# Ordering on the Scalar engine between the last expert's activation split and the previous expert's down products, in the epilogue after the expert loop

A Trainium2 kernel in raw Bass, reviewed for correctness before it was run.

## The reference

~~~python
import jax, jax.numpy as jnp
from jax import lax
import numpy as np
D_MODEL = 1024
BATCH = 1
SEQ = 512
DEPTH = 1
DEC_BATCH = 8
DEC_SEQ = 4
PAST_LEN = 4096
PAGE_SIZE = 128
MIX_WIDTH = D_MODEL
POOL_WIDTH = MIX_WIDTH // 2
POOL_WINDOWS = (2, 4, 8, 16)
POOL_GROUPS = len(POOL_WINDOWS)
POOL_GROUP_DIM = POOL_WIDTH // POOL_GROUPS
POOL_BUF = max(POOL_WINDOWS) - 1
SGU_WIDTH = MIX_WIDTH - POOL_WIDTH
SGU_HEADS = 4
SGU_HEAD_DIM = SGU_WIDTH // SGU_HEADS
CHUNK = 128
IN_WIDTH = POOL_WIDTH + 2 * SGU_WIDTH
N_EXPERTS = 32
TOP_K = 4
D_FF = D_MODEL
SWIGLU_LIMIT = 7.0
SWIGLU_ALPHA = 1.702
MOE_BLOCK = 128
PLE_DIM = 256
RMS_EPS = 1e-6
LN_EPS = 1e-5
kernel_name = "hybrid_pool_sgu_moe_decoder_step"
def rmsnorm(x, g):
    xf = x.astype(jnp.float32)
    y = xf * lax.rsqrt(jnp.mean(xf * xf, axis=-1, keepdims=True) + RMS_EPS)
    return (y * g.astype(jnp.float32)).astype(x.dtype)
def head_layernorm(v, g, b):
    vf = v.astype(jnp.float32)
    mu = jnp.mean(vf, axis=-1, keepdims=True)
    var = jnp.mean(jnp.square(vf - mu), axis=-1, keepdims=True)
    y = (vf - mu) * lax.rsqrt(var + LN_EPS) * g.astype(jnp.float32) + b.astype(jnp.float32)
    return y.astype(v.dtype)
def pool_mix(z, prefix, pos0, w_pool, pool_scale):
    B, L, _ = z.shape
    ext = jnp.concatenate([prefix.astype(z.dtype), z], axis=1)
    cs = jnp.cumsum(ext.astype(jnp.float32), axis=1)
    cs = jnp.pad(cs, ((0, 0), (1, 0), (0, 0)))
    pos = pos0 + jnp.arange(L)
    outs = []
    for g, w in enumerate(POOL_WINDOWS):
        cols = slice(g * POOL_GROUP_DIM, (g + 1) * POOL_GROUP_DIM)
        hi = cs[:, POOL_BUF + 1:POOL_BUF + 1 + L, cols]
        lo = cs[:, POOL_BUF + 1 - w:POOL_BUF + 1 - w + L, cols]
        cnt = jnp.minimum(w, pos + 1).astype(jnp.float32)[None, :, None]
        outs.append((hi - lo) / cnt)
    pooled = jnp.stack(outs, axis=2)
    diff = pooled - z.astype(jnp.float32).reshape(B, L, POOL_GROUPS, POOL_GROUP_DIM)
    y = jnp.einsum('blgc,gcd->blgd', diff.astype(z.dtype), w_pool) * pool_scale
    return y.reshape(B, L, POOL_WIDTH), ext[:, -POOL_BUF:]
def sgu_mix(v, w_s, b_s):
    B, L, H, dh = v.shape
    n_chunks = -(-L // CHUNK)
    pad = n_chunks * CHUNK - L
    vp = jnp.pad(v, ((0, 0), (0, pad), (0, 0), (0, 0))).reshape(B, n_chunks, CHUNK, H, dh)
    mask = jnp.tril(jnp.ones((CHUNK, CHUNK), dtype=bool))
    ws = jnp.where(mask[None], w_s, jnp.zeros_like(w_s))
    mixed = jnp.einsum('hij,bcjhd->bcihd', ws, vp) + b_s.T[None, None, :, :, None]
    return mixed.reshape(B, n_chunks * CHUNK, H, dh)[:, :L]
def mixer(h, pool_prefix, pos0, w_in, w_pool, pool_scale, sgu_ln_g, sgu_ln_b, sgu_w, sgu_b, w_out):
    B, L, _ = h.shape
    z = h @ w_in
    z_pool = z[..., :POOL_WIDTH]
    z_uv = jax.nn.gelu(z[..., POOL_WIDTH:], approximate=False)
    u = z_uv[..., :SGU_WIDTH].reshape(B, L, SGU_HEADS, SGU_HEAD_DIM)
    v = z_uv[..., SGU_WIDTH:].reshape(B, L, SGU_HEADS, SGU_HEAD_DIM)
    a_out, pool_buf = pool_mix(z_pool, pool_prefix, pos0, w_pool, pool_scale)
    v = head_layernorm(v, sgu_ln_g, sgu_ln_b)
    b_out = (u * sgu_mix(v, sgu_w, sgu_b)).reshape(B, L, SGU_WIDTH)
    mix = jnp.concatenate([a_out, b_out], axis=-1) @ w_out
    return mix, pool_buf, v.reshape(B, L, SGU_WIDTH)
def moe(h, w_router, b_router, w_up, b_up, w_down, b_down):
    B, L, D = h.shape
    T = B * L
    x = h.reshape(T, D)
    logits = (x @ w_router + b_router).astype(jnp.float32)
    top_logit, top_idx = lax.top_k(logits, TOP_K)
    top_w = jax.nn.softmax(top_logit, axis=-1).astype(x.dtype)
    A = T * TOP_K
    flat_e = top_idx.reshape(-1)
    flat_tok = jnp.arange(A) // TOP_K
    flat_w = top_w.reshape(-1)
    order = jnp.argsort(flat_e)
    sorted_e = flat_e[order]
    counts = jnp.bincount(flat_e, length=N_EXPERTS)
    padded = (counts + MOE_BLOCK - 1) // MOE_BLOCK * MOE_BLOCK
    pad_end = jnp.cumsum(padded)
    pad_start = pad_end - padded
    sort_start = jnp.cumsum(counts) - counts
    dest = pad_start[sorted_e] + (jnp.arange(A) - sort_start[sorted_e])
    n_blocks = -(-A // MOE_BLOCK) + N_EXPERTS
    n_slots = n_blocks * MOE_BLOCK
    slot_tok = jnp.full((n_slots,), T, dtype=jnp.int32).at[dest].set(flat_tok[order].astype(jnp.int32))
    slot_w = jnp.zeros((n_slots,), x.dtype).at[dest].set(flat_w[order])
    block_e = jnp.minimum(jnp.searchsorted(pad_end, jnp.arange(n_blocks) * MOE_BLOCK, side='right'),
                          N_EXPERTS - 1)
    x_pad = jnp.concatenate([x, jnp.zeros((1, D), x.dtype)], axis=0)
    xb = x_pad[slot_tok].reshape(n_blocks, MOE_BLOCK, D)
    def expert_block(args):
        xe, e = args
        gu = xe @ w_up[e] + b_up[e]
        glu = jnp.minimum(gu[:, :D_FF], SWIGLU_LIMIT)
        lin = jnp.clip(gu[:, D_FF:], -SWIGLU_LIMIT, SWIGLU_LIMIT)
        act = glu * jax.nn.sigmoid(SWIGLU_ALPHA * glu) * (lin + 1.0)
        return act @ w_down[e] + b_down[e]
    yb = lax.map(expert_block, (xb, block_e))
    y = jnp.zeros((T + 1, D), x.dtype).at[slot_tok].add(yb.reshape(n_slots, D) * slot_w[:, None])
    return y[:T].reshape(B, L, D)
def layer(x, p, pool_prefix, pos0, norm_mix, w_in, w_pool, pool_scale, sgu_ln_g, sgu_ln_b,
          sgu_w, sgu_b, w_out, norm_ffn, w_router, b_router, w_up, b_up, w_down, b_down,
          w_ple_gate, w_ple_proj):
    mix, pool_buf, v = mixer(rmsnorm(x, norm_mix), pool_prefix, pos0, w_in, w_pool, pool_scale,
                             sgu_ln_g, sgu_ln_b, sgu_w, sgu_b, w_out)
    x = x + mix
    x = x + moe(rmsnorm(x, norm_ffn), w_router, b_router, w_up, b_up, w_down, b_down)
    x = x + jax.nn.sigmoid(x @ w_ple_gate) * (p.astype(x.dtype) @ w_ple_proj)
    return x, pool_buf, v
def setup_inputs(seed: int = 0) -> dict:
    key = jax.random.key(seed)
    ks = jax.random.split(key, 32)
    f32 = jnp.float32
    nrm = lambda k, shape, scale: jax.random.normal(k, shape, f32) * scale
    return {
        "x_prompt": nrm(ks[0], (BATCH, SEQ, D_MODEL), 1.0),
        "x_sample": nrm(ks[1], (DEC_BATCH, DEC_SEQ, D_MODEL), 1.0),
        "state_pool": nrm(ks[2], (DEPTH, DEC_BATCH, POOL_BUF, POOL_WIDTH), 1.0),
        "p_prompt": nrm(ks[3], (DEPTH, BATCH, SEQ, PLE_DIM), 1.0),
        "p_sample": nrm(ks[4], (DEPTH, DEC_BATCH, DEC_SEQ, PLE_DIM), 1.0),
        "norm_mix": 1.0 + nrm(ks[5], (DEPTH, D_MODEL), 0.01),
        "w_in": nrm(ks[6], (DEPTH, D_MODEL, IN_WIDTH), D_MODEL ** -0.5),
        "w_pool": nrm(ks[7], (DEPTH, POOL_GROUPS, POOL_GROUP_DIM, POOL_GROUP_DIM), POOL_GROUP_DIM ** -0.5),
        "pool_scale": 1.0 + nrm(ks[8], (DEPTH, POOL_GROUPS, POOL_GROUP_DIM), 0.1),
        "sgu_ln_g": 1.0 + nrm(ks[9], (DEPTH, SGU_HEADS, SGU_HEAD_DIM), 0.01),
        "sgu_ln_b": nrm(ks[10], (DEPTH, SGU_HEADS, SGU_HEAD_DIM), 0.01),
        "sgu_w": nrm(ks[11], (DEPTH, SGU_HEADS, CHUNK, CHUNK), CHUNK ** -0.5),
        "sgu_b": 1.0 + nrm(ks[12], (DEPTH, SGU_HEADS, CHUNK), 0.1),
        "w_out": nrm(ks[13], (DEPTH, MIX_WIDTH, D_MODEL), MIX_WIDTH ** -0.5),
        "norm_ffn": 1.0 + nrm(ks[14], (DEPTH, D_MODEL), 0.01),
        "w_router": nrm(ks[15], (DEPTH, D_MODEL, N_EXPERTS), D_MODEL ** -0.5),
        "b_router": nrm(ks[16], (DEPTH, N_EXPERTS), 0.01),
        "w_up": nrm(ks[17], (DEPTH, N_EXPERTS, D_MODEL, 2 * D_FF), D_MODEL ** -0.5),
        "b_up": nrm(ks[18], (DEPTH, N_EXPERTS, 2 * D_FF), 0.01),
        "w_down": nrm(ks[19], (DEPTH, N_EXPERTS, D_FF, D_MODEL), D_FF ** -0.5),
        "b_down": nrm(ks[20], (DEPTH, N_EXPERTS, D_MODEL), 0.01),
        "w_ple_gate": nrm(ks[21], (DEPTH, D_MODEL, D_MODEL), D_MODEL ** -0.5),
        "w_ple_proj": nrm(ks[22], (DEPTH, PLE_DIM, D_MODEL), PLE_DIM ** -0.5),
        "norm_final": 1.0 + nrm(ks[23], (D_MODEL,), 0.01),
    }
def reference(x_prompt, x_sample, state_pool, p_prompt, p_sample, norm_mix, w_in, w_pool,
              pool_scale, sgu_ln_g, sgu_ln_b, sgu_w, sgu_b, w_out, norm_ffn, w_router, b_router,
              w_up, b_up, w_down, b_down, w_ple_gate, w_ple_proj, norm_final):
    xp, xs = x_prompt, x_sample
    zero_prefix = jnp.zeros((x_prompt.shape[0], POOL_BUF, POOL_WIDTH), x_prompt.dtype)
    pool_p, pool_s, v_s = [], [], []
    for i in range(DEPTH):
        lw = (norm_mix[i], w_in[i], w_pool[i], pool_scale[i], sgu_ln_g[i], sgu_ln_b[i], sgu_w[i],
              sgu_b[i], w_out[i], norm_ffn[i], w_router[i], b_router[i], w_up[i], b_up[i],
              w_down[i], b_down[i], w_ple_gate[i], w_ple_proj[i])
        xp, bp, _ = layer(xp, p_prompt[i], zero_prefix, 0, *lw)
        xs, bs, vs = layer(xs, p_sample[i], state_pool[i], PAST_LEN, *lw)
        pool_p.append(bp)
        pool_s.append(bs)
        v_s.append(vs)
    y_prompt = rmsnorm(xp, norm_final)
    y_sample = rmsnorm(xs, norm_final)
    new_pool_prompt = jnp.stack(pool_p, axis=0)
    new_pool_sample = jnp.stack(pool_s, axis=0)
    new_sgu_v_sample = jnp.stack(v_s, axis=0)
    return (y_prompt, y_sample, new_pool_prompt, new_pool_sample, new_sgu_v_sample)
_drawn_inputs = setup_inputs
def setup_inputs(seed=0):
    import zlib
    import numpy as np
    out = dict(_drawn_inputs(seed))
    spreads = {}
    factors = {'sgu_ln_g': 19.588,
     'sgu_ln_b': 65.024,
     'b_up': 8.0,
     'b_down': 59.875,
     'norm_final': 194.799,
     'norm_mix': 2.748,
     'norm_ffn': 10.959,
     'b_router': 8.0}
    for name, (base, spread) in spreads.items():
        noise = np.random.default_rng([zlib.crc32(name.encode()), seed]).standard_normal(out[name].shape)
        drawn = base * np.exp(spread * noise) if base else spread * noise
        out[name] = __import__('jax').numpy.asarray(drawn.astype(out[name].dtype))
    for name, factor in factors.items():
        out[name] = (out[name] * factor).astype(out[name].dtype)
    return out
~~~

## The kernel before

This version failed with a data race:

~~~text
RaceCondition: Single-core race (core 0)
WRITE(aT_hi) without proper synchronization with prior op READ(aT_hi) which is PE instruction #6151, but this WRITE is only synchronized with PE instructions through #6149.
Prior Instruction I-3725 :  PE Matmult out=[dt.float32@ps_set+2560:[[4096, 128], [1, 512]]] in=[dt.float32r@w_lo_set+2560:[[6144, 128], [1, 512]], dt.float32r@aT_hi_set+768:[[1024, 128], [1, 128]]] start_tensor_calc=False stop_tensor_calc=False tile_size=(128, 128) tile_position=(0, 0) 
Current Instruction I-1609 : ACT Activation wait:S[activation_transposed]>=R[Activation_tmp_1606] out=[dt.float32r@aT_hi_set:[[1024, 128], [1, 1024]]] in=[dt.float32@ps_set+3072:[[4096, 128], [1, 1024]], 0, 1, 0] func=ActivationFunctionType.Copy  update:S[aT_hi_ready]++1
~~~

Parts that the change does not touch are left out, as marked.

~~~python
from contextlib import ExitStack
import concourse.bass as bass
from concourse import mybir
F32 = mybir.dt.float32
F32R = mybir.dt.float32r
I32 = mybir.dt.int32
U32 = mybir.dt.uint32
ALU = mybir.AluOpType
ACT = mybir.ActivationFunctionType
AX = mybir.AxisListType
P = 128
RING = 6
SPLIT = 3
UP_CHUNKS = 8
DN_CHUNKS = 4
STEP_CHUNKS = UP_CHUNKS + DN_CHUNKS
POOL_LO = (4, 10)
FIRST_GATHER = 6
NO_ROW = 4096
def build(nc, x_prompt, x_sample, state_pool, p_prompt, p_sample, norm_mix, w_in, w_pool, pool_scale,
          sgu_ln_g, sgu_ln_b, sgu_w, sgu_b, w_out, norm_ffn, w_router, b_router, w_up, b_up, w_down,
          b_down, w_ple_gate, w_ple_proj, norm_final,
          y_prompt, y_sample, new_pool_prompt, new_pool_sample, new_sgu_v):
    SEQ, D = x_prompt.shape[1:]
    DB, DS = x_sample.shape[:2]
    NS = DB * DS
    T = SEQ + NS
    TT = SEQ // P + 1
    LAST = TT - 1
    NT = [P] * LAST + [NS]
    PW = state_pool.shape[3]
    PB = state_pool.shape[2]
    G = PW // P
    WINDOWS = (2, 4, 8, 16)
    KD = D // P
    IN = w_in.shape[2]
    SG = (IN - PW) // 2
    E = w_router.shape[2]
    FF = w_down.shape[2]
    TOPK = 4
    PD = w_ple_proj.shape[1]
    KP = PD // P
    OVER = T * TOPK // P - 1
    NBLK = E + OVER + 2
    LEAD = 16
    SB = LEAD + DS
    EXT = LEAD + SEQ + DB * SB
    NORM_EPS, LN_EPS = 1e-6, 1e-5
    LIMIT, ALPHA = 7.0, 1.702
    xn_dram = nc.dram_tensor("xn_rows", [T, D], F32, kind="Internal").ap()
    y4_dram = nc.dram_tensor("expert_rows", [T * TOPK, D], F32, kind="Internal").ap()
# ... lines 52 to 54 left out
    with ctx:
        def sb(name, shape, dt=F32, scope=ctx):
            return scope.enter_context(nc.sbuf_tensor(name, shape, dt))
        def sem(name):
            return ctx.enter_context(nc.semaphore(name))
# ... lines 60 to 215 left out
        HT = T // 2
        assert SEQ > HT
        STORES = 3 + DB
        YB = 2
        YK_SLOT = (4, 0)
        ps = ctx.enter_context(nc.psum_tensor("ps", [P, 8, 512], F32))
        START = [("xT", 0), ("v", 0), ("xT", 1), ("xT", 2), ("v", 1), ("xT", 3), ("xT", 4), ("v", 2), ("misc", 0), ("v", 3),
                 ("blockw", 0), ("v", 4)]
        assert TT == 5
        JOBS = [(name, "A" if name[0] in ("xT", "v") else "V") for name in START]
# ... lines 226 to 241 left out
        JOB = {name: n for n, (name, _) in enumerate(JOBS)}
        EMPTIED = {}
        for n, (name, who) in enumerate(JOBS):
            EMPTIED[name] = sum(w == who for _, w in JOBS[:n + 1])
        TOTAL = {who: sum(w == who for _, w in JOBS) for who in "AV"}
# ... lines 247 to 292 left out
        s_hused = sem("chunk_hi_used")
        s_lused = sem("chunk_lo_used")
        s_picks = sem("picks_ready")
        s_rowps = sem("slots_summed")
# ... lines 297 to 339 left out
        LOS = {"V": [sum(c % STEP_CHUNKS not in POOL_LO for c in range(s)) for s in range(2 * STEP_CHUNKS + 1)],
               "P": [sum(c % STEP_CHUNKS in POOL_LO for c in range(s)) for s in range(2 * STEP_CHUNKS + 1)]}
        PER = {"V": STEP_CHUNKS - len(POOL_LO), "P": len(POOL_LO)}
        def lo_by(s):
            return "P" if s % STEP_CHUNKS in POOL_LO else "V"
        def wait_lo(eng, J, s):
            who = lo_by(s)
            eng.wait_ge(s_lo[who], PER[who] * J + LOS[who][s] + 1)
        def wait_hi(eng, J, s):
            eng.wait_ge(s_hi, STEP_CHUNKS * J + s + 1)
        def wait_split_used(eng, used, J, s):
            if not (isinstance(J, int) and STEP_CHUNKS * J + s < SPLIT):
                eng.wait_ge(used, STEP_CHUNKS * J + s - SPLIT + 1)
        def wait_landed(eng, J, s):
            eng.wait_ge(ring[s % RING], 32 * J + 16 * (s // RING) + 16)
# ... lines 355 to 387 left out
        def _(sp):
# ... lines 389 to 422 left out
            def raw_free(J, s):
                if isinstance(J, int):
                    sp.wait_ge(s_job, JOB[("u", G - 1) if s in (RING - 2, RING - 1) else ("out", LAST)] + 1)
                    if STEP_CHUNKS * J + s >= RING:
                        wait_hi(sp, J, s - RING)
                        wait_lo(sp, J, s - RING)
                    return
                who = lo_by(s - RING)
                hi = sp.to_reg(J * STEP_CHUNKS + (s - RING + 1))
                lo = sp.to_reg(J * PER[who] + (LOS[who][s - RING] + 1))
                sp.wait_ge(s_job, JOB[("out", LAST)] + 1)
# ... lines 434 to 476 left out
            J = n_over + (E - 1)
            gate_v = w_ple_gate.rearrange("a (c j p) n -> (a c) p j n", p=P, j=2)
            for c in range(DN_CHUNKS):
                raw_free(J, STEP_CHUNKS + c)
                sp.dma_start(raw[:, c, :].rearrange("p (j n) -> p j n", j=2), gate_v[c]).then_inc(ring[c], 16)
            sp.wait_ge(s_atp, n_over + E)
# ... lines 483 to 501 left out
        def _(pool):
# ... lines 503 to 602 left out
            def lo_part(J, s):
                wait_split_used(pool, s_lused, J, s)
                wait_hi(pool, J, s)
                pool.tensor_tensor(w_lo[:, s % SPLIT, :], raw[:, s % RING, :], w_hi[:, s % SPLIT, :].bitcast(F32),
                                   ALU.subtract).then_inc(s_lo["P"], 1)
            def swish(u):
                pool.wait_ge(s_sig, u + 1)
                pool.tensor_tensor(sig[:], glu[:], sig[:], ALU.mult).then_inc(s_gs, 1)
            def step(J, scatters=True):
                for x in range(STEP_CHUNKS):
                    s = UP_CHUNKS + x
                    if x == 7:
                        gather(J + 2)
                        if scatters:
                            scatter(J - 1, 3)
                    if lo_by(s) == "P":
                        lo_part(J, s)
                swish(J + 1)
            gather(0)
            gather(1)
            for s in range(UP_CHUNKS):
                if lo_by(s) == "P":
                    lo_part(0, s)
            swish(0)
            step(0, scatters=False)
            step(1)
            with pool.Fori(2, E - 1) as J:
                step(J)
            n_over = pool.value_load(over_i[0:1, 0:1], min_val=0, max_val=OVER)
            with pool.If(n_over > 0):
                with pool.Fori(0, OVER) as b:
                    with pool.If(b < n_over):
                        step(b + (E - 1))
            for x in range(DN_CHUNKS):
                if lo_by(UP_CHUNKS + x) == "P":
                    lo_part(n_over + (E - 1), UP_CHUNKS + x)
            scatter(n_over + (E - 2), 2)
            scatter(n_over + (E - 1), 1)
            for t in range(TT):
                pool.wait_ge(s_var3, t + 1)
                pool.tensor_tensor(rstd3[:, t:t + 1], var3[:, t:t + 1], half_neg[:, 0:1], ALU.pow).then_inc(s_rstd3, 1)
        @block.scalar
        def _(act):
            act.dma_start(gain[:], norm_mix[0].partition_broadcast(P)).then_inc(ld["gain"], 16)
            def square1(t):
                act.wait_ge(s_x[t], 16)
                if t == LAST:
                    act.wait_ge(s_resid0, 1)
                if t >= 1:
                    act.wait_ge(s_sq, t)
                act.activation(junk[:], resid[:, t, :], ACT.Square, accum_out=sq1[:, t:t + 1]).then_inc(s_sq, 1)
            square1(0)
            for what, t in START:
                if what == "xT":
                    job_filled(act, ("xT", t))
                    act.activation(xT[:, :, t * P:(t + 1) * P],
                                   banks(("xT", t)).rearrange("p a (b n) -> p (a b) n", n=P),
                                   ACT.Copy).then_inc(s_emptied["A"], 1)
                    for ts in {0: (1, 2, 3), 1: (4,)}.get(t, ()):
                        square1(ts)
                elif what == "v":
                    job_filled(act, ("v", t))
                    act.activation(v_sb[0:NT[t], t, :], bank(("v", t))[0:NT[t], :], ACT.Gelu).then_inc(s_emptied["A"], 1)
                if (what, t) == ("xT", LAST):
                    act.wait_ge(ld["w_z"], 32)
                    for i, ks in enumerate(w_z_halves):
                        act.activation(w_z_hi[i][:], w_z_sb[:, ks, :], ACT.Copy).then_inc(s_wzh, 1)
                    for i in range(TT):
                        act.wait_ge(s_emptied["A"], EMPTIED[("xT", i)])
                        act.activation(xTh[:, :, i * P:i * P + NT[i]], xT[:, :, i * P:i * P + NT[i]], ACT.Copy).then_inc(s_xh, 1)
            act.wait_ge(ld["w_u"], 32)
            act.activation(w_u_hi[:], w_u_sb[:], ACT.Copy).then_inc(s_wuh, 1)
            act.wait_ge(s_ext0, 2)
            act.wait_ge(s_emptied["V"], EMPTIED[("misc", 0)])
            for g in range(G):
                name = ("z", g)
                job_filled(act, name)
                new = bank(name, 1)[:, SEQ - HT:HT]
                act.activation(ext[:, g, LEAD:LEAD + HT], bank(name)[:, 0:HT], ACT.Copy)
                act.activation(ext[:, g, LEAD + HT:LEAD + SEQ], bank(name, 1)[:, 0:SEQ - HT], ACT.Copy)
                act.activation(new_cols[:, g, :], new, ACT.Copy)
                act.activation(ext[:, g, LEAD + SEQ:].rearrange("p (b s) -> p b s", b=DB)[:, :, LEAD:],
                               new.rearrange("p (b s) -> p b s", b=DB), ACT.Copy).then_inc(s_emptied["A"], 1)
            job_filled(act, ("newpool", 0))
            act.activation(pool_rows[0:PB, :], bank(("newpool", 0))[0:PB, :], ACT.Copy).then_inc(s_achain, 1)
            act.activation(pool_rows_s[0:NS, :], bank(("newpool", 0), 1)[0:NS, :], ACT.Copy).then_inc(s_emptied["A"], 1)
            act.wait_ge(s_achain, 1)
            act.dma_start(new_pool_prompt[0, 0], pool_rows[0:PB, :]).then_inc(s_out, 16)
            act.wait_ge(s_emptied["A"], EMPTIED[("newpool", 0)])
            for b in range(DB):
                act.dma_start(new_pool_sample[0, b, PB - DS:PB, :], pool_rows_s[b * DS:(b + 1) * DS, :]).then_inc(s_out, 16)
            for g in range(G):
                name = ("u", g)
                job_filled(act, name)
                act.activation(uT[:, g, :].rearrange("p (b n) -> p b n", b=2), banks(name)[:, :, 0:HT],
                               ACT.Gelu).then_inc(s_emptied["A"], 1)
            act.wait_ge(s_v, TT)
            act.dma_start(new_sgu_v.rearrange("a b s c -> (a b s) c"), v_sb[0:NS, LAST, :]).then_inc(s_out, 16)
            act.wait_ge(s_mix, 2 * G)
            act.wait_ge(s_out, 16 * STORES)
            for i in range(2):
                act.dma_start(bias_raw[i * E:(i + 1) * E, 0:2 * FF], b_up[0]).then_inc(ld["bias"], 16)
                act.dma_start(bias_raw[i * E:(i + 1) * E, 2 * FF:], b_down[0]).then_inc(ld["bias"], 16)
            def square2(t):
                act.wait_ge(s_emptied["V"], EMPTIED[("out", t)])
                act.wait_ge(s_sq, TT + t)
                act.activation(junk[:], resid[:, t, :], ACT.Square, accum_out=sq2[:, t:t + 1]).then_inc(s_sq, 1)
            def bias_high():
                act.wait_ge(ld["bias"], 64)
                act.activation(bias_hl[0:2 * E, :], bias_raw[0:2 * E, :], ACT.Copy).then_inc(s_bias_hi, 1)
            def p_transposed(t):
                job_filled(act, ("pT", t))
                n = NT[t]
                act.activation(pT[:, :, t * P:t * P + n],
                               bank(("pT", t))[:, 0:KP * P].rearrange("p (k n) -> p k n", n=P)[:, :, 0:n],
                               ACT.Copy).then_inc(s_emptied["A"], 1)
            def ple_out(t):
                job_filled(act, ("ple", t))
                act.activation(ple[0:NT[t], t, :], banks(("ple", t))[0:NT[t]].rearrange("p a n -> p (a n)"),
                               ACT.Copy).then_inc(s_emptied["A"], 1)
            square2(0)
            for t in range(TT):
                if t + 1 < TT:
                    square2(t + 1)
                if t == 1:
                    bias_high()
                if t == LAST - 1:
                    for i in range(TT):
                        p_transposed(i)
                if t == LAST:
                    act.wait_ge(s_bias, 2)
                    ple_out(0)
                if t >= 2:
                    act.wait_ge(s_job, JOB[("logits", t - 2)] + 1)
                job_filled(act, ("h2T", t))
                act.activation(h2T[:, t % 2, :, :], banks(("h2T", t)).rearrange("p a (b n) -> p (a b) n", n=P),
                               ACT.Copy).then_inc(s_emptied["A"], 1)
            ple_out(1)
            def hi_part(J, s):
                wait_landed(act, J, s)
                wait_split_used(act, s_hused, J, s)
                if not (isinstance(J, int) and STEP_CHUNKS * J + s < SPLIT):
                    wait_lo(act, J, s - SPLIT)
                act.activation(w_hi[:, s % SPLIT, :], raw[:, s % RING, :], ACT.Copy).then_inc(s_hi, 1)
            for t in range(TT):
                act.wait_ge(s_xrow[t], 16)
            act.wait_ge(s_job, JOB[("logits", LAST)] + 1)
            hi_part(0, 0)
            hi_part(0, 1)
            for t in range(TT):
                act.wait_ge(s_top, t + 1)
                act.activation(exps[:, t, :], top8[:, t, 0:TOPK], ACT.Exp, bias=neg_max[:, t:t + 1],
                               accum_out=exp_sum[:, t:t + 1]).then_inc(s_exp, 1)
            ple_out(2)
            ple_out(3)
            def xT_high(u):
                act.wait_ge(s_xtp, u + 1)
                act.activation(xT_hi[:].rearrange("p k n -> p (k n)"), tp, ACT.Copy).then_inc(s_xhi, 1)
            def aT_high(u):
                act.wait_ge(s_atp, u + 1)
                act.activation(aT_hi[:].rearrange("p k n -> p (k n)"), tp, ACT.Copy).then_inc(s_ahi, 1)
            def sigmoid(u):
                act.wait_ge(s_glu, u + 1)
                act.activation(sig[:], glu[:], ACT.Sigmoid, scale=ALPHA).then_inc(s_sig, 1)
            def y_out(u, chunks):
                act.wait_ge(s_lused, chunks)
                if not (isinstance(u, int) and u == 0):
                    act.wait_ge(s_scat, 16 * u)
                act.activation(y_rows[:], dn, ACT.Copy).then_inc(s_y, 1)
            def step(J, first=False):
                for x in range(STEP_CHUNKS):
                    hi_part(J, UP_CHUNKS + x)
                    if x == 0 and first:
                        sigmoid(0)
                    if x == 2 and not first:
                        y_out(J - 1, STEP_CHUNKS * J + UP_CHUNKS)
                    if x == 4:
                        aT_high(J)
                    if x == 11:
                        sigmoid(J + 1)
                xT_high(J + 2)
            hi_part(0, 2)
            act.wait_ge(s_route, 1)
            xT_high(0)
            ple_out(LAST)
            for s in range(3, UP_CHUNKS):
                hi_part(0, s)
            act.wait_ge(s_lused, UP_CHUNKS)
            xT_high(1)
            step(0, first=True)
            step(1)
            with act.Fori(2, E - 1) as J:
                step(J)
            n_over = act.value_load(over_i[0:1, 0:1], min_val=0, max_val=OVER)
            with act.If(n_over > 0):
                with act.Fori(0, OVER) as b:
                    with act.If(b < n_over):
                        step(b + (E - 1))
            J = n_over + (E - 1)
            def gate_high(c):
                wait_landed(act, J, STEP_CHUNKS + c)
                act.activation(gate_hi[c][:].rearrange("p j n -> p (j n)"), raw[:, c, :], ACT.Copy).then_inc(s_ghi, 1)
            hi_part(J, UP_CHUNKS)
            hi_part(J, UP_CHUNKS + 1)
            aT_high(J)
            y_out(n_over + (E - 2), J * STEP_CHUNKS + UP_CHUNKS)
            hi_part(J, UP_CHUNKS + 2)
            hi_part(J, UP_CHUNKS + 3)
            act.wait_ge(s_act, n_over + E)
            act.wait_ge(s_xlo, n_over + (E + 1))
            gate_high(0)
            gate_high(1)
            y_out(J, J * STEP_CHUNKS + STEP_CHUNKS)
            gate_high(2)
            gate_high(3)
            act.wait_ge(s_glo, DN_CHUNKS)
            for t in range(TT):
                act.wait_ge(s_x2tp, t + 1)
                if t >= 2:
                    act.wait_ge(s_gmm, t - 1)
                act.activation(x2T_hi[:, t % 2, :, :].rearrange("p k n -> p (k n)"), ps[:, 4 + 2 * (t % 2):6 + 2 * (t % 2), :].rearrange("p a n -> p (a n)"),
                               ACT.Copy).then_inc(s_x2h, 1)
                if t >= 1:
                    tail_gate(act, t - 1)
            tail_gate(act, LAST)
        @block.tensor
        def _(pe):
            pe.wait_ge(s_ident, 1)
            def transposes(name, src):
                job_free(pe, name)
                for k in range(KD):
                    mm = pe.transpose(bank(name, k // 4)[:, (k % 4) * P:(k % 4 + 1) * P], src[:, k * P:(k + 1) * P], ident[:])
                mm.then_inc(s_job, 1)
            def project_v(t):
                name = ("v", t)
                job_free(pe, name)
                pe.wait_ge(s_emptied["A"], EMPTIED[("xT", t)])
                pe.wait_ge(ld["w_v"], 32)
                for k in range(KD):
                    mm = pe.matmul(bank(name), xT[:, k, t * P:(t + 1) * P], w_v_sb[:, k, :], start=(k == 0), stop=(k == KD - 1))
                mm.then_inc(s_job, 1)
            def misc():
                name = ("misc", 0)
                job_free(pe, name)
                pe.wait_ge(s_wpart, 1)
                pe.wait_ge(ld["state"], 32)
                for h in range(G):
                    pe.transpose(bank(name)[:, h * P:(h + 1) * P], sgu_w_sb[:, h, :], ident[:])
                n = DB * PB
                for g in range(G):
                    pe.transpose(bank(name, 1)[:, g * n:(g + 1) * n], state_sb[0:n, g * P:(g + 1) * P], ident[0:n, 0:n])
                pe.transpose(bank(name, 1)[:, G * n:G * n + G], scale4[:], ident[0:G, 0:G]).then_inc(s_job, 1)
            def block_weights():
                name = ("blockw", 0)
                job_free(pe, name)
                pe.wait_ge(s_chain, 1)
                pe.wait_ge(s_emptied["V"], EMPTIED[("misc", 0)])
                for h in range(G):
                    mm = pe.matmul(bank(name)[0:NS, h * DS:(h + 1) * DS], rep[0:DS, :], wsT[0:DS, h, 0:DS], start=True, stop=True)
                mm.then_inc(s_job, 1)
            for what, t in START:
                if what == "xT":
                    pe.wait_ge(s_xn, t + 1)
                    transposes(("xT", t), xn[:, t % 2, :])
                elif what == "v":
                    project_v(t)
                elif what == "misc":
                    misc()
                else:
                    block_weights()
            def project(name, w_hi_of, w_lo, g, x_low):
                job_free(pe, name)
                cols = slice(g * P, (g + 1) * P)
                for k in range(KD):
                    for b in range(2):
                        half = slice(b * HT, (b + 1) * HT)
                        pe.matmul(bank(name, b)[:, 0:HT], w_hi_of(k)[:, cols], xTh[:, k, half], start=(k == 0), stop=False,
                                  skip_group_check=True)
                        pe.matmul(bank(name, b)[:, 0:HT], w_lo[:, k, cols], xTh[:, k, half], start=False, stop=False,
                                  skip_group_check=True)
                for k in range(KD):
                    if x_low:
                        pe.wait_ge(s_xl, k + 1)
                    for b in range(2):
                        half = slice(b * HT, (b + 1) * HT)
                        mm = pe.matmul(bank(name, b)[:, 0:HT], w_hi_of(k)[:, cols], xTl[:, k, half], start=False,
                                       stop=(k == KD - 1), skip_group_check=True)
                mm.then_inc(s_job, 1)
            pe.wait_ge(s_wzh, 2)
            pe.wait_ge(s_wzl, 2)
            pe.wait_ge(s_xh, TT)
            for g in range(G):
                project(("z", g), lambda k: w_z_hi[k // (KD // 2)][:, k % (KD // 2)], w_z_lo, g, x_low=(g == 0))
            name = ("newpool", 0)
            job_free(pe, name)
            pe.wait_ge(s_emptied["A"], EMPTIED[("z", G - 1)])
            for g in range(G):
                pe.transpose(bank(name)[0:PB, g * P:(g + 1) * P], ext[:, g, LEAD + SEQ - PB:LEAD + SEQ], ident[:])
            for g in range(G):
                mm = pe.transpose(bank(name, 1)[0:NS, g * P:(g + 1) * P], new_cols[:, g, :], ident[:])
            mm.then_inc(s_job, 1)
            pe.wait_ge(s_wuh, 1)
            pe.wait_ge(s_wul, 1)
            pe.wait_ge(ld["pool_w"], 16)
            for g in range(G):
                project(("u", g), lambda k: w_u_hi[:, k], w_u_lo, g, x_low=False)
                name = ("pool", g)
                job_free(pe, name)
                pe.wait_ge(s_diff, g + 1)
                pe.matmul(bank(name), w_pool_sb[:, g, :], diff[:, 0:SEQ], start=True, stop=True)
                pe.matmul(bank(name, 1)[:, 0:NS], w_pool_sb[:, g, :], diff[:, SEQ:T], start=True, stop=True).then_inc(s_job, 1)
                name = ("gating", g)
                job_free(pe, name)
                pe.wait_ge(s_v, TT)
                pe.wait_ge(s_emptied["V"], EMPTIED[("blockw", 0)])
                for t in range(LAST):
                    pe.matmul(bank(name)[:, t * P:(t + 1) * P], v_sb[:, t, g * P:(g + 1) * P], wsT[:, g, :], start=True, stop=True)
                pe.matmul(bank(name, 1)[:, 0:NS], v_sb[0:NS, LAST, g * P:(g + 1) * P], block_w[0:NS, g, :],
                          start=True, stop=True).then_inc(s_job, 1)
            pe.wait_ge(ld["w_out"], 16)
            pe.wait_ge(ld["router"], 32)
            pe.wait_ge(s_const, 14)
            def embedding(t):
                name = ("ple", t)
                n = NT[t]
                job_free(pe, name)
                pe.wait_ge(s_emptied["A"], EMPTIED[("pT", t)])
                for b in range(2):
                    for k in range(KP):
                        mm = pe.matmul(bank(name, b)[0:n, :], pT[:, k, t * P:t * P + n], w_proj_sb[:, k, b * 512:(b + 1) * 512],
                                       start=(k == 0), stop=(k == KP - 1))
                mm.then_inc(s_job, 1)
            for i in range(TT + 2):
                if i < TT:
                    name = ("out", i)
                    n = NT[i]
                    job_free(pe, name)
                    for ks in w_z_halves:
                        for b in range(2):
                            for k in range(ks.start, ks.stop):
                                if i == 0 and b == 0:
                                    pe.wait_ge(s_mix, 2 * G - 1 if k < KD - 1 else 2 * G)
                                    if k == KD // 2:
                                        pe.wait_ge(ld["w_out2"], 16)
                                    if k == 3 * KD // 4:
                                        pe.wait_ge(ld["w_out3"], 16)
                                rows_k = ext[:, k, LEAD + i * P:LEAD + i * P + n] if k < G else uT[:, k - G, i * P:i * P + n]
                                w = (w_out_a, w_out_b)[k // (KD // 2)][:, k % (KD // 2), b * 512:(b + 1) * 512]
                                mm = pe.matmul(bank(name, b)[0:n, :], rows_k, w, start=(k == 0), stop=(k == KD - 1),
                                               skip_group_check=True)
                    mm.then_inc(s_job, 1)
                if i == LAST:
                    pe.wait_ge(ld["ple"], 16)
                    pe.wait_ge(ld["p"], 32)
                    for t in range(TT):
                        name = ("pT", t)
                        n = NT[t]
                        job_free(pe, name)
                        for k in range(KP):
                            mm = pe.transpose(bank(name)[:, k * P:k * P + n], p_sb[0:n, t, k * P:(k + 1) * P], ident[0:n, 0:n])
                        mm.then_inc(s_job, 1)
                if i == TT:
                    embedding(0)
                if 0 <= i - 1 < TT:
                    pe.wait_ge(s_xn, TT + i)
                    transposes(("h2T", i - 1), xn[:, (i - 1) % 2, :])
                if 0 <= i - 2 < TT:
                    t = i - 2
                    name = ("logits", t)
                    job_free(pe, name)
                    pe.wait_ge(s_emptied["A"], EMPTIED[("h2T", t)])
                    pe.matmul(bank(name)[:, 0:E], ones[0:1, :], b_router_sb[:], start=True, stop=False)
                    for k in range(KD):
                        mm = pe.matmul(bank(name)[:, 0:E], h2T[:, t % 2, k, :], w_router_sb[:, k, :], start=False, stop=(k == KD - 1))
                    mm.then_inc(s_job, 1)
            embedding(1)
            name = ("rank", 0)
            job_free(pe, name)
            pe.wait_ge(s_mask, TT)
            rk = bank(name)[:, 0:TT * E]
            pe.matmul(rk, before[:], mask[:].rearrange("p t e -> p (t e)"), start=True, stop=False)
            for t in range(LAST):
                n = LAST - t
                mm = pe.matmul(rk[:, (t + 1) * E:].rearrange("p (t e) -> p t e", e=E), ones[:],
                          mask[:, t:t + 1, :].to_broadcast([P, n, E]), start=False, stop=(t == LAST - 1))
            mm.then_inc(s_job, 1)
            name = ("count", 0)
            job_free(pe, name)
            for t in range(TT):
                mm = pe.matmul(bank(name)[:, 0:E], ones[:], mask[:, t, :], start=(t == 0), stop=(t == LAST))
            mm.then_inc(s_job, 1)
            name = ("slots", 0)
            job_free(pe, name)
            pe.wait_ge(s_picks, 1)
            for t in range(TT):
                mm = pe.matmul(bank(name)[:, 0:1], picks[:, t, :], tok_slot[:, 1, t:t + 1], start=(t == 0), stop=(t == LAST))
            mm.then_inc(s_job, 1)
            embedding(2)
            embedding(3)
            pe.wait_ge(s_emptied["A"], TOTAL["A"] - 1)
            pe.wait_ge(s_emptied["V"], TOTAL["V"])
            def slots(u):
                pe.wait_ge(s_picks, u + 1)
                pe.wait_ge(s_rows, u)
                if not (isinstance(u, int) and u <= 2):
# ... lines 1008 to 1038 left out
            def lo_products(J, s, out, parts, last):
                wait_lo(pe, J, s)
                for k, (xh, xl, base, width) in enumerate(parts):
                    for c in range(0, width, 512):
                        mm = pe.matmul(out[:, c:c + 512], xh, w_lo[:, s % SPLIT, base + c:base + c + 512],
                                       start=False, stop=last and k == len(parts) - 1, skip_group_check=True)
                mm.then_inc(s_lused, 1)
            def up_start(u):
                pe.wait_ge(s_xhi, u + 1)
# ... lines 1048 to 1116 left out
            J = n_over + (E - 1)
# ... lines 1118 to 1141 left out
        def _(dve):
# ... lines 1143 to 1300 left out
            def lo_part(J, s):
                wait_split_used(dve, s_lused, J, s)
                wait_hi(dve, J, s)
                dve.tensor_tensor(w_lo[:, s % SPLIT, :], raw[:, s % RING, :], w_hi[:, s % SPLIT, :].bitcast(F32),
# ... lines 1305 to 1351 left out
            LINKS = 5 + 2 + 1
# ... lines 1353 to 1388 left out
            def clamps(u, chunks):
                dve.wait_ge(s_lused, chunks)
                dve.tensor_scalar(glu[:], gu[:, 0:FF], LIMIT, None, ALU.min).then_inc(s_glu, 1)
                dve.tensor_scalar(lin[:], gu[:, FF:], LIMIT, -LIMIT, ALU.min, ALU.max).then_inc(s_lin, 1)
# ... lines 1393 to 1397 left out
            def step(J, first=False):
                moe["n"] = 0
                for x in range(STEP_CHUNKS):
                    s = UP_CHUNKS + x
                    if x == 1 and first:
# ... lines 1403 to 1412 left out
                    if x == 10:
                        clamps(J + 1, STEP_CHUNKS * J + 2 * UP_CHUNKS)
                activation(J + 1)
                bias_picks(J + 2)
# ... lines 1417 to 1461 left out
            J = n_over + (E - 1)
# ... lines 1463 to 1467 left out
            if lo_by(UP_CHUNKS + 3) == "V":
                lo_part(J, UP_CHUNKS + 3)
            dve.wait_ge(s_lused, n_over * STEP_CHUNKS + E * STEP_CHUNKS)
            for c in range(DN_CHUNKS):
                dve.wait_ge(s_ghi, c + 1)
# ... lines 1473 to 1521 left out
_INS = ["x_prompt", "x_sample", "state_pool", "p_prompt", "p_sample", "norm_mix", "w_in", "w_pool", "pool_scale",
        "sgu_ln_g", "sgu_ln_b", "sgu_w", "sgu_b", "w_out", "norm_ffn", "w_router", "b_router", "w_up", "b_up",
        "w_down", "b_down", "w_ple_gate", "w_ple_proj", "norm_final"]
_OUTS = [(1, 512, 1024), (8, 4, 1024), (1, 1, 15, 512), (1, 8, 15, 512), (1, 8, 4, 512)]
def kernel(**inputs):
# ... lines 1527 to 1532 left out
    for name in _INS:
        a = _np.ascontiguousarray(inputs[name])
        arrays[f"in_{name}_dram"] = a
        args.append(nc.dram_tensor(f"in_{name}_dram", a.shape, _mybir.dt.from_np(a.dtype), kind="ExternalInput").ap())
    for i, shape in enumerate(_OUTS):
        args.append(nc.dram_tensor(f"out_{i}_dram", shape, _mybir.dt.from_np(_np.dtype("float32")), kind="ExternalOutput").ap())
# ... lines 1539 to 1542 left out
~~~

## The change

The expert loop splits each transposed activation tile into a high and a low fp32r part, and the tensor engine multiplies both with split weights. In the epilogue the last expert's `aT_high(J)` is issued ahead of `y_out` for the expert before it. The change makes the Scalar engine wait until the tensor engine has counted off every weight chunk through the previous expert's down projection before it rewrites `aT_hi`. The rest of the epilogue schedule stays as it was.

~~~diff
--- before.py
+++ after.py
@@ -803,8 +803,9 @@
                 wait_landed(act, J, STEP_CHUNKS + c)
                 act.activation(gate_hi[c][:].rearrange("p j n -> p (j n)"), raw[:, c, :], ACT.Copy).then_inc(s_ghi, 1)
             hi_part(J, UP_CHUNKS)
             hi_part(J, UP_CHUNKS + 1)
+            act.wait_ge(s_lused, J * STEP_CHUNKS + UP_CHUNKS)
             aT_high(J)
             y_out(n_over + (E - 2), J * STEP_CHUNKS + UP_CHUNKS)
             hi_part(J, UP_CHUNKS + 2)
             hi_part(J, UP_CHUNKS + 3)
~~~

## The check

The check is the build for the chip, then a run in the instruction-level simulator with its race detector on. The run must end, and the outputs must be finite and agree with the reference within bounds. The ways it can end:

A. it passes
B. a data race: two accesses to the same memory (SBUF, PSUM or DRAM) that nothing orders, a PSUM bank conflict among them
C. a semaphore race: a wait that different increments can meet, or an increment or clear that is not ordered with a wait and can change what the wait sees
D. deadlock or hang: instructions wait on each other for ever, whether the build finds the cycle, the simulator stops, or the run times out
E. NaN or inf turns up in an output or on the way
F. wrong values: finite, but they differ from the reference by more than the check allows
G. a read of memory that was never written or still holds another tile's data, or an access out of bounds
H. the build refuses the kernel: no space, an operand or instruction that the hardware rules do not allow, or a check of the builder such as low-precision accumulation
I. the chip stops the program with an error

## The review, before the run

**Which access raced.** The earlier report has PE reading `aT_hi` at +768, which is k=6, and `w_lo` at +2560, which is split slot 1, columns 512 and up. It writes `ps`+2560, which is bank 5.

The waits give the chunk order. `clamps(J + 1, STEP_CHUNKS * J + 2 * UP_CHUNKS)` and `y_out(J - 1, STEP_CHUNKS * J + UP_CHUNKS)` fit only if a step runs up(J+1) as s=8..15, then down(J) as s=16..19. Down chunk c=3 is s=19, 19%3=1, and its first k is 6. The read is therefore the second of the four lo matmuls of the last down chunk of expert J-1.

ACT was ordered through #6149, which fits the last transpose that raises `s_atp`. PE transposes act(J) and only then issues this lo group.

**Loop or epilogue.** In `step`, `y_out(J - 1, 12J+8)` runs at x==2 and `aT_high(J)` at x==4, so the loop already has the `s_lused` wait. `step(0)` has no earlier reader. Only the epilogue calls `aT_high(J)` before `y_out`. A PE index near 6150 also fits about 32 experts of roughly 160 to 170 matmuls plus the prologue.

**Is the new count right?** Eight chunks precede step 0 and each step adds twelve. After the last step, index J-1, the total is 8+12J. The new wait asks for `J * STEP_CHUNKS + UP_CHUNKS`, exactly that number. The 12J+8th increment sits on the last matmul of the racing group (`mm.then_inc(s_lused, 1)`), so #6150 to #6153 are all covered. Matmuls complete in program order, as the Trainium skill's TensorE page states, so earlier hi products reading `aT_hi` are covered as well. One less would be too few.

**Can it hang?** The racing lo group was already executing while `aT_hi` for J was unwritten, so PE does not need `s_ahi`=J+1 to reach it. There is no wait inside the matmul loops of `lo_products`. The weight chunk's hi part was made in the last step, and its lo part belongs to the Vector engine (`lo_by(19)`: 19%12=7, not in `POOL_LO`). `y_out` waited for the same value next, so ACT gains no new dependency except that `s_ahi` comes later.

**Other users of the area.**
- `aT_lo`: its computation needs the new `aT_hi`, so it should follow the later `s_ahi` and inherit the order. The Vector code is not shown.
- `tp`, banks 6 and 7: `s_atp` still guards the read.
- `y_rows`: `act.wait_ge(s_scat, 16 * u)` remains in both epilogue calls. Pool reaches `scatter(n_over + (E - 2), 2)` after its lo part of chunk 10, which needs `hi_part(J, 10)`. That comes before `y_out(J)`, so there is no cycle.
- Gate chunks: s=12..15 land in ring slots 0..3 and wait for 32J+48, which is the third load past 2J. `raw_free` waits for hi and lo of s-6.
- `gate_hi[2]` and `gate_hi[3]` come after 12J+12, when all of the last expert's products are counted. `gate_hi[0]` and `gate_hi[1]` wait for `s_act` and `s_xlo`.
- The wait expression is the one already passed to `y_out`, so it should build. Shapes, dtypes and numerics do not change.

**Least trusted place.** The epilogue still calls `aT_high(J)` before `y_out` of J-1, which reads banks 4 and 5. In the loop the order is the reverse, so a PE wait on `s_ahi` alone would imply that `y_out` of J-1 has read those banks. In the epilogue PE must also wait on `s_y` before down(J) starts in them. Those PE lines are not shown. An explicit `s_y` wait is the natural way to guard one accumulator pair, but it cannot be confirmed.

The earlier run also stopped here, so aliasing of the gate and final-norm buffers beyond this point was not exercised by that run.

Chances: A 0.63, B 0.23, C 0.02, D 0.04, E 0.01, F 0.03, G 0.01, H 0.02, I 0.01.

Forecast: A

## The result

The version passed the check.

## Why

**What the earlier failure pins down.** The tool names a PE read of `aT_hi` at +768 against the ACT write of all 1024 columns. At 128 columns per k, +768 is k=6. `w_lo` at +2560 is split slot 1 (2048 columns each), columns 512 and up, and `ps`+2560 is bank 5.

The count in `clamps(J + 1, STEP_CHUNKS * J + 2 * UP_CHUNKS)` covers all of up(J+1) only if a step takes up(J+1) before down(J). The last down chunk is then s=19, and 19 % 3 = 1 agrees with the slot. So the read belongs to the last lo group of an expert's down projection.

The ACT write waits on a register value. In the loop, that write always follows `y_out(J - 1, STEP_CHUNKS * J + UP_CHUNKS)`, and `y_out` begins with `act.wait_ge(s_lused, chunks)`. `step(0, first=True)` skips it but has no earlier reader. That leaves the epilogue, where `aT_high(J)` stood ahead of `y_out`.

**Why the new wait is enough.** With J = n_over + (E-1), the racing chunk has global index 12(J-1)+19 = 12J+7, counted from 0. Its `mm.then_inc(s_lused, 1)` raises `s_lused` to 12J+8, which is exactly `J * STEP_CHUNKS + UP_CHUNKS`. The increment sits on the last matmul of the group, so the whole group is covered. The passing run agrees: before and after differ only in this line, and the reported race is gone.

**Why it does not hang.** Chunk 12J+7 needs nothing that comes after the wait in ACT's order. Its high part is made at x=11 of the last step. Its low part belongs to the Vector engine, since 7 is not in `POOL_LO = (4, 10)`. The next `y_out` asked for the same count already, so that part of its wait is now met on arrival.

**Small slips that would break it (none of them run).**
- A count of 12J+7 could pass before the last group has finished, and the four reads of chunk 12J+7 would again be unordered.
- The same wait placed after `aT_high(J)` would protect nothing. `y_out` already had it there in the failing version.
- A count of 12J+12 would hang. In ACT's code order the wait stands before `hi_part(J, UP_CHUNKS + 2)`. Chunk 12J+10 needs that high part through `wait_hi` in `lo_part`, so the count could not pass 12J+10.

**Other risky places.** `y_out(J)` waits for `s_scat` at 16J. Pool reaches `scatter(n_over + (E - 2), 2)` after its low part of chunk 10, whose high part precedes `y_out(J)` on ACT. The gate splits run after `act.wait_ge(s_act, n_over + E)`. No race or hang was reported in either place.

**What stays open.** The PE lines that guard banks 4 and 5 before the last down projection, and the Vector lines that write the low part of the activation tile, are left out above. The pass says the checked run was clean there, but not by which line. How many overflow blocks that run took is not shown, so whether the conditional steps ran is unknown.

## On a chip

No run on a chip is shown. The new ordering rests on a semaphore increment attached to the matmul itself, which the Trainium skill's PSUM page says fires on completion. Chip timing, and overflow counts other than the checked run's, stay open; nothing shown covers them.

## The review in hindsight

The forecast was right. The deciding step was to turn the tool's offsets into a chunk: k=6 and slot 1 give s=19, and its increment is the 12J+8th, the value the new wait asks for. The review then showed that the loop already has this wait ahead of `aT_high`, so only the epilogue lacked it. It also showed that chunk 12J+7 needs nothing behind the wait, which closed the hang.

The 0.23 on a data race went mainly to PE's guard on banks 4 and 5, whose lines are left out above; naming that place without forecasting a fault there was sound. The estimate that PE #6150 fits about 32 experts is loose: the matmuls per expert were not counted out on the page. It carried little weight, since the order of `y_out` and `aT_high` in the loop had already excluded the loop.

## What to carry to other kernels

When an epilogue repeats a loop's calls in another order, list the waits that each call gave to the ones after it in the loop. Here `y_out` carried the `s_lused` wait that protected `aT_hi`, and moving `aT_high` ahead of it lost that protection. When the wait is added back, count the increments up to the last reader and check that nothing this count needs comes after the wait on the same engine.
